# A change to a kernel

A Trainium2 kernel in raw Bass. Each change is traced through the code before it is run; then its result is given, and at the end why.

## The inputs

From the reference program:

~~~python
D_MODEL = 1024
BATCH = 1
SEQ = 512
DEPTH = 2
CHUNK = 64
Q_BLOCK = 128
N_A_LAYERS = DEPTH // 2
N_B_LAYERS = DEPTH - N_A_LAYERS
RWKV_HEAD = 64
RWKV_HEADS = D_MODEL // RWKV_HEAD
DECAY_LORA = 64
ICLR_LORA = 64
GATE_LORA = 160
LNX_EPS = 64e-5
MLA_HEADS = 16
QK_NOPE = 64
QK_ROPE = 32
V_HEAD = 64
Q_LORA = 384
KV_LORA = 256
ROPE_THETA = 10000.0
NEG_INF = -1e30
D_FF = 2816
CONV_W = 3
NORM_EPS = 1e-6
DEPTH_2 = 1
POOL_WIDTH = 512
POOL_WINDOWS = (2, 4, 8, 16)
N_POOL_GROUPS = len(POOL_WINDOWS)
POOL_GROUP = POOL_WIDTH // N_POOL_GROUPS
N_Q_HEADS = 8
N_KV_HEADS = 2
HEAD_DIM = 64
Q_GROUP = N_Q_HEADS // N_KV_HEADS
Q_WIDTH = N_Q_HEADS * HEAD_DIM
KV_WIDTH = N_KV_HEADS * HEAD_DIM
WINDOW = 128
BLOCK = 128
N_BRANCHES = 2
IN_WIDTH = POOL_WIDTH + Q_WIDTH + 2 * KV_WIDTH + N_BRANCHES * D_MODEL
D_FF_2 = ((8 * D_MODEL + 3 * 256 - 1) // (3 * 256)) * 256
EPS = 1e-6
_drawn_inputs = setup_inputs
def setup_inputs(seed=0):
    out = dict(first_inputs(seed))
    for name, value in second_inputs(seed + 1).items():
        if name != "x":
            out[name + "_2"] = value
    return out
def setup_inputs(seed=0):
    import zlib
    import numpy as np
    out = dict(_drawn_inputs(seed))
    spreads = {}
    factors = {'ffn_conv_b': 6.281,
     'a_w1': 8.0,
     'a_w2': 8.0,
     'norm_mix_2': 4.552,
     'pool_scale_2': 5.578,
     'sink_2': 64.0,
     'norm_ffn_2': 2.993}
    for name, (base, spread) in spreads.items():
        noise = np.random.default_rng([zlib.crc32(name.encode()), seed]).standard_normal(out[name].shape)
        drawn = base * np.exp(spread * noise) if base else spread * noise
        out[name] = __import__('jax').numpy.asarray(drawn.astype(out[name].dtype))
    for name, factor in factors.items():
        out[name] = (out[name] * factor).astype(out[name].dtype)
    return out
~~~

## The kernel

This version passes the check below. Parts that the changes do not touch are left out, as marked.

~~~python
from contextlib import ExitStack
import numpy as np
import concourse.bass as bass
from concourse import mybir
F32 = mybir.dt.float32
F32R = mybir.dt.float32r
ALU = mybir.AluOpType
ACT = mybir.ActivationFunctionType
AX = mybir.AxisListType
P = 128
T = 512
D = 1024
DT = D // P
TT = T // P
HEAD = 64
CHUNK = 64
NCH = T // CHUNK
# ... lines 18 to 20 left out
SLOTS = 4
# ... lines 22 to 32 left out
LEVELS = 5
NEG = -1e30
def columns(layout):
    at, out = 0, {}
    for name, n in layout:
        out[name] = (at, n)
        at += n
    return out, at
# ... lines 41 to 51 stand in the diff
def phase_list():
    out = [("r", 8, (8,) * 4), ("k", 8, (8,) * 4), ("v", 8, (8,) * 4), ("lora", 4, (8,) * 4), ("w_o", 8, (8,) * 4)]
    def ffn(tag):
        for p, kt in enumerate(PARTS):
# ... lines 56 to 67 left out
BY_SLOT = ("heads", "mix")
# ... lines 69 to 99 left out
MIXES = {"r": (0, 0, "b"), "k": (1, 1, "a"), "v": (2, 2, "b"), "w1": (3, 3, "a"), "a1": (4, 4, "b"), "g1": (5, 5, "a")}
# ... lines 101 to 130 left out
def build(nc, dram, out_d):
    with ExitStack() as ctx:
# ... lines 133 to 137 left out
        def at(name, shape, offset, dt=F32):
# ... lines 139 to 162 left out
        def const(name, rows=slice(0, P), lo=0, hi=None):
            a, n = CONST[name] if name in CONST else LATE[name]
            return (consts if name in CONST else late)[rows, a + lo:a + (n if hi is None else hi)]
# ... lines 166 to 169 left out
        def tile(buf, j, lo=0, hi=T, rows=slice(0, P)):
            if isinstance(j, int):
                return buf[rows, j, lo:hi]
            return buf[rows, bass.ds(j, 1), lo:hi].rearrange("p a t -> p (a t)")
# ... lines 174 to 180 left out
        def scratch(name, shape=(P, T)):
            return at("rw_" + name, shape, next(rows_free))
        (sig_w, cum, inv_decay, a_gate, k_sq, k_norm, k_clamp, k_inv, kk, a_dec, b_tok, b_dec, k_fac, k_new,
         k_dec, r_dec, rkr, v_s) = (scratch(n) for n in (
             "sig_w cum inv_decay a_gate k_sq k_norm k_clamp k_inv kk a_dec b_tok b_dec k_fac k_new k_dec "
             "r_dec rkr v_s").split())
# ... lines 187 to 193 stand in the diff
        decay = at("decay", [P, NCH, CHUNK + 1], G0)
        lora2 = at("lora2", [P, 3, P], G1)
# ... lines 196 to 202 left out
        v_tok = [at(f"v_tok{p}", [P, TT, HEAD], B0 + 1024 * p) for p in range(2)]
# ... lines 204 to 206 left out
        ends = at("ends", [P, NCH, 1], place(32))
        ZW = T + 2 * PAD
# ... lines 209 to 222 left out
        bank = [ctx.enter_context(nc.psum_tensor(f"bank{b}", [P, T], F32)) for b in range(8)]
        def signals(text):
            return [ctx.enter_context(nc.semaphore(n)) for n in text.split()]
# ... lines 226 to 236 left out
        (lora_loaded, lora_done, prep_step, near_ready, norm_step, ends_copied, sigw_ready, agate_ready, ggate_ready, ksq_ready, vs_ready,
         cum_ready, ksum_ready, knorm_ready, decay_ready, invdec_ready, adec_ready, bdec_ready,
         kdec_ready, rdec_ready, rkr_ready, rkrsum_ready, bonus_ready) = signals(
            "lora_loaded lora_done prep_step near_ready norm_step ends_copied sigw_ready agate_ready ggate_ready ksq_ready vs_ready cum_ready "
            "ksum_ready knorm_ready decay_ready invdec_ready adec_ready bdec_ready kdec_ready rdec_ready "
            "rkr_ready rkrsum_ready bonus_ready")
        (turned, natural, scored, masked, seed_ready, seed_turned, inv_first, off_ready, z_done,
         prod_ready, grown, inv_ready, invt_ready, x_done, x_ready2, wu_done, w_ready, u_ready, tr_done,
         tr_ready, rhat_done, rhat_ready, gain_done, gain_ready, carried, state_ready, y_done, y_ready,
         mean_done, dev_ready, devsq_ready, var_done, ystd_ready, tile_done, z_high, z_low) = signals(
            "turned natural scored masked seed_ready seed_turned inv_first off_ready z_done prod_ready grown "
            "inv_ready invt_ready x_done x_ready2 wu_done w_ready u_ready tr_done tr_ready rhat_done "
            "rhat_ready gain_done gain_ready carried state_ready y_done y_ready mean_done dev_ready "
            "devsq_ready var_done ystd_ready tile_done z_high z_low")
        (rope_term, rope_k, kv_ready, q_nope, q_rope, vtok_done, vtok_ready, s_done, max_ready, bias_ready,
         exp_done, pinv_ready, prob_ready, pt_done, pt_ready, o_done, o_high, o_low) = signals(
            "rope_term rope_k kv_ready q_nope q_rope vtok_done vtok_ready s_done max_ready bias_ready exp_done "
            "pinv_ready prob_ready pt_done pt_ready o_done o_high o_low")
# ... lines 255 to 260 left out
        def half_blocks(ap, lv, odd):
            pairs = ap.rearrange("p (b two s) -> p b two s", two=2, s=2 ** lv)
            return pairs[:, :, odd, :]
        def fixed_wait(eng):
            eng.wait_ge(const_loaded, 32)
# ... lines 266 to 268 left out
        def read_down(act, i, r, c, first=0):
# ... lines 270 to 272 left out
            act.activation(down[:, first + r, :], bank[r][:, :], ACT.Copy).then_inc(bank_free[r], 1)
# ... lines 274 to 279 left out
        def _(sp):
# ... lines 281 to 285 left out
            def load(name):
                def body(i, r, c):
                    n = KS[name][r]
                    src = dram[f"{name}{r}"][bass.ds(i, 1)] if name in BY_SLOT else dram[name][bass.ds(SLOTS * i + r, 1)]
                    sp.wait_ge(w_split[r], c)
                    sp.dma_start(raw[r][:, 0:n, :], src.rearrange("a p k n -> p (a k) n")).then_inc(w_loaded[r], 16)
# ... lines 292 to 328 left out
        def _(pool):
            with pool.Fori(0, DT) as j:
                for lv in range(1, LEVELS + 1):
                    for p in range(2):
                        if lv == 1:
# ... lines 334 to 340 stand in the diff
            def high(name, i, r, c):
                n = KS[name][r]
                act.wait_ge(w_loaded[r], (c + 1) * 16)
                act.wait_ge(unit_done[r], c)
                act.activation(w_hi[r][:, 0:n, :], raw[r][:, 0:n, :], ACT.Copy).then_inc(w_high[r], 1)
# ... lines 346 to 350 left out
            def root_mean(name):
# ... lines 352 to 355 left out
                act.activation(std[:, :], bank[7][:, :], ACT.Sqrt, scale=1.0 / (n * P),
                               bias=const("eps")).then_inc(std_ready, 1)
# ... lines 358 to 383 left out
            def normed(name, dst):
                first, n = NORMED_AT[name]
                for j in range(n):
                    act.wait_ge(normed_tmp, SCALED_AT[name] + j + 1)
                    act.activation(dst[0][:, j, :], tmp[j % 2][:, :], ACT.Copy).then_inc(normed_high, 1)
# ... lines 389 to 393 left out
            def mix_high_of(phase, j, par):
                q, _, dst = MIXES[phase]
                act.wait_ge(mix_tmp, j + (q * DT + 1))
                act.activation(tile(opnd[dst][0], j), tmp[par][:, :], ACT.Copy).then_inc(mix_high, 1)
# ... lines 398 to 423 left out
            def read_lora(i, r, c):
                act.wait_ge(unit_done[r], c + 1)
                rows = (slice(0, 64), slice(64, P), slice(0, P), slice(0, G_REST))[r]
                dst = (lora_wa, lora_wa, lora_g0, lora_g1)[r]
# ... lines 428 to 435 left out
            def prep_inputs(q):
                act.wait_ge(lora_loaded, q * 32 + 32)
                act.activation(k_sq[:, :], tile(k_t, q), ACT.Square, scale=tv("k_k")).then_inc(ksq_ready, 1)
                act.activation(v_s[:, :], tile(v_t, q), ACT.Copy).then_inc(vs_ready, 1)
# ... lines 440 to 447 left out
            def prep_decay(q, first=False):
# ... lines 449 to 451 left out
                c3 = cum[:, :].rearrange("p (c t) -> p c t", c=NCH)
                act.activation(decay[:, :, 1:CHUNK + 1], c3, ACT.Exp, scale=-DECAY_C).then_inc(decay_ready, 1)
                act.activation(inv_decay[:, :], cum[:, :], ACT.Exp, scale=DECAY_C).then_inc(invdec_ready, 1)
                gate_there = act.to_reg(q * 3 + 3)
                fixed_wait(act)
                act.wait_ge(lora_done, gate_there)
                act.wait_ge(vs_ready, q + 1)
                act.activation(tile(v_t, q), bank[3][:, :], ACT.Copy).then_inc(ggate_ready, 1)
            def natural_copy(q, n):
                b, dst = ((0, a_nat), (1, b_nat), (2, k_nat), (3, v_nat))[n]
                act.wait_ge(turned, q * 4 + (n + 1))
                act.activation(dst[:, :, :], bank[b][:, :].rearrange("p (c n) -> p c n", c=TT), ACT.Copy)\
                    .then_inc(natural, 1)
# ... lines 465 to 475 stand in the diff
            def deviation_root(j):
                act.wait_ge(var_done, j + 1)
                act.activation(y_std[:, :], bank[7][:, :], ACT.Sqrt, bias=const("lnx_eps")).then_inc(ystd_ready, 1)
            def core(j, ahead=True):
# ... lines 480 to 486 stand in the diff
                        act.activation(x_nat[:, :, :], bank[7][:, :].rearrange("p (c n) -> p c n", c=TT), ACT.Copy)\
                            .then_inc(x_ready2, 1)
                    if ahead:
                        if lv == 1:
                            if not isinstance(j, int):
# ... lines 492 to 500 left out
                act.activation(w_nat[:, :, :], bank[4][:, :].rearrange("p (c n) -> p c n", c=TT), ACT.Copy)\
# ... lines 502 to 523 left out
            for j in range(DT):
                act.activation(opnd["a"][0][:, j, :], z_t[:, j, :], ACT.Copy).then_inc(z_high, 1)
# ... lines 526 to 568 left out
            def head(i, r, c):
                p = r // 2
                act.wait_ge(unit_done[r], c + 1)
                if r % 2 == 0:
                    act.activation(kf[p][0:NOPE, :], bank[r][0:NOPE, :], ACT.Copy).then_inc(kv_ready, 1)
                    act.activation(v_tr[p][NOPE:P, :], bank[r][NOPE:P, :], ACT.Copy).then_inc(bank_free[r], 1)
                else:
                    act.activation(qf[p][0:NOPE, :], bank[r][0:NOPE, :], ACT.Copy).then_inc(q_nope, 1)
                if r == SLOTS - 1:
                    attend(i)
            def attend(i):
                for p in range(2):
                    act.wait_ge(vtok_done, i * 2 + (p + 1))
                    act.activation(v_tok[p][:, :, :], bank[6 + p][:, 0:TT * HEAD].rearrange("p (c n) -> p c n", c=TT),
                                   ACT.Copy).then_inc(vtok_ready, 1)
# ... lines 584 to 663 left out
        def _(dve):
# ... lines 665 to 681 left out
            def residual(name, gain, tag=None):
                for j in range(DT):
# ... lines 684 to 687 left out
                    dve.tensor_tensor(x[:, j, :], x[:, j, :], tmp[j % 2][:, :], ALU.add).then_inc(x_ready, 1)
# ... lines 689 to 708 left out
            def mix_tmp_of(phase, j, par):
                q, which, _ = MIXES[phase]
                dve.wait_ge(mix_base, j + (q * DT + 1))
                dve.scalar_tensor_tensor(tmp[par][:, :], tile(hp, j, 0, T), column(vecs, VEC["mu"][0] + which * DT, j),
                                         sq[par][:, :], ALU.mult, ALU.add).then_inc(mix_tmp, 1)
            def mix_low_of(phase, j, par):
                q, _, dst = MIXES[phase]
# ... lines 716 to 738 left out
            dve.tensor_scalar(omu[:, :], vecs[:, mu0:mu0 + 48], -1.0, 1.0, ALU.mult, ALU.add).then_inc(omu_ready, 1)
# ... lines 740 to 758 left out
            def chunks(buf):
                return buf[:, :].rearrange("p (c t) -> p c t", c=NCH)
            def halves(buf, h):
                return buf[:, h:NCH:2, :]
            def halves_of(b):
                return bank[b][:, 0:TT * HEAD].rearrange("p (c n) -> p c n", c=TT)
            def quads(b):
                return bank[b][:, :].rearrange("p (c n) -> p c n", c=TT)
# ... lines 767 to 773 stand in the diff
                dve.wait_ge(lora_loaded, q * 32 + 32)
                dve.tensor_scalar(omka, tv("k_a"), -1.0, 1.0, ALU.mult, ALU.add).then_inc(prep_step, 1)
# ... lines 776 to 781 left out
            def prep_cum(q):
                dve.wait_ge(sigw_ready, q + 1)
                dve.tensor_tensor_scan(cum[:, :], const("scan"), sig_w[:, :], 0.0, ALU.mult, ALU.add)\
                    .then_inc(cum_ready, 1)
            def prep_factor(q):
                dve.wait_ge(agate_ready, q + 1)
                dve.wait_ge(prep_step, step(q, "omka"))
                dve.tensor_scalar(k_fac[:, :], a_gate[:, :], tv("k_a"), omka, ALU.mult, ALU.add).then_inc(prep_step, 1)
# ... lines 790 to 815 left out
            def prep_r(q):
                dve.wait_ge(decay_ready, q + 1)
                dve.tensor_tensor(chunks(r_dec), tile(r_t, q).rearrange("p (c t) -> p c t", c=NCH),
                                  decay[:, :, 1:CHUNK + 1], ALU.mult).then_inc(rdec_ready, 1)
# ... lines 820 to 824 left out
            def masks(q):
                dve.wait_ge(decay_ready, q + 1)
                dve.tensor_copy(ends[:, :, :], decay[:, :, CHUNK:CHUNK + 1]).then_inc(ends_copied, 1)
# ... lines 828 to 843 stand in the diff
                dve.wait_ge(ystd_ready, j + 1)
                dve.reciprocal(y_rstd[:, :], y_std[:, :]).then_inc(norm_step, 1)
# ... lines 846 to 848 left out
                dve.tensor_scalar(y_dev[:, :], y_n[:, :], vec("lnx_w", j), vec("lnx_b", j), ALU.mult, ALU.add)\
# ... lines 850 to 852 left out
                dve.tensor_tensor(y_n[:, :], y_dev[:, :], tile(k_t, j), ALU.add).then_inc(norm_step, 1)
# ... lines 854 to 856 left out
            def core(j, ahead=True):
                q = j + 1
                for lv in range(1, LEVELS + 1):
                    if ahead and lv == 4:
                        prep_cum(q)
                    for p in range(2):
                        b = 4 - 4 * p
# ... lines 864 to 876 stand in the diff
                        elif ahead and lv == 2 and p == 1:
# ... lines 878 to 892 left out
                dve.tensor_copy(u_nat[:, :, :], quads(5)).then_inc(u_ready, 1)
# ... lines 894 to 896 left out
                half = const("ident_half").unsqueeze(1).broadcast_to([P, TT, HEAD])
# ... lines 898 to 904 stand in the diff
                dve.wait_ge(ends_copied, j + 1)
                for h in range(2):
                    dve.tensor_tensor(halves(gain, h), halves_of(6 + h),
# ... lines 908 to 914 stand in the diff
                    dve.wait_ge(carried, j * (NCH - 2) + ch)
                    dve.scalar_tensor_tensor(states[:, ch + 1, :], bank[ch % 2][:, 0:HEAD], ends[:, ch, 0:1],
                                             gain[:, ch, :], ALU.mult, ALU.add).then_inc(state_ready, 1)
# ... lines 918 to 950 left out
            def ffn(tag):
                for p, kt in enumerate(PARTS):
                    hidden = HIDDEN_AT[tag] + sum(PARTS[:p])
                    def gate_up(i, r, c):
                        h = 2 * i + (hidden + r // 2)
                        if r % 2 == 0:
# ... lines 957 to 969 left out
                            dve.scalar_tensor_tensor(gconv[:, :], gpad[:, 1:T + 1], column(vecs, base + 1, 4 * ft),
                                                     gconv[:, :], ALU.mult, ALU.add).then_inc(conv0, 1)
                            dve.wait_ge(conv0, h + 1)
                            dve.scalar_tensor_tensor(gconv[:, :], gpad[:, 0:T], column(vecs, base, 4 * ft),
                                                     gconv[:, :], ALU.mult, ALU.add).then_inc(conv_done, 1)
# ... lines 975 to 986 left out
                    def read_down_proj(i, r, c):
                        t = SLOTS * i + r
                        dst = tile(x if tag == "f2" else m, t)
                        dve.wait_ge(unit_done[r], c + 1)
                        if p == 0 and tag != "f2":
                            dve.tensor_copy(dst, bank[r][:, :]).then_inc(bank_free[r], 1)
# ... lines 993 to 1084 left out
            for g, w in enumerate(POOL_W):
                src, length = z2[:, g, :], ZW
                k = 1
                while k < w:
                    dst = win[(wins + 0) % 2]
# ... lines 1090 to 1093 left out
                    src, length, k = dst, length - k, 2 * k
# ... lines 1095 to 1110 left out
            with dve.Fori(0, 4) as j:
                def biased(t):
                    p, n, o = t % 2, t // 2, 8 * (t % 4)
                    lo, hi = max(n - 1, 0), min(n + 2, TT)
# ... lines 1115 to 1148 left out
            def mix(i, r, c):
# ... lines 1150 to 1154 left out
                if r == SLOTS - 1:
                    for s in (2, 3):
                        dve.wait_ge(bank_free[s], i + (START["mix"][s] + 1))
                    dve.tensor_tensor(tmp[0][:, :], gates[2][:, :], gates[3][:, :], ALU.add).then_inc(merged_tmp, 1)
# ... lines 1159 to 1162 left out
            def add_out(i, r, c):
                t = SLOTS * i + r
                dve.wait_ge(unit_done[r], c + 1)
                dve.tensor_tensor(tile(x, t), tile(x, t), bank[r][:, :], ALU.add).then_inc(bank_free[r], 1)
# ... lines 1167 to 1177 left out
        def _(pe):
            def dense(name, operand, ready=None, then=None, norm_of=None, norm_in=None):
                def body(i, r, c):
                    hi, lo = operand(r)
# ... lines 1182 to 1218 left out
            for phase in ("r", "k", "v"):
                q, _, src = MIXES[phase]
                dense(phase, lambda r: opnd[src], lambda r, k: pe.wait_ge(mix_low, q * DT + k + 1))
# ... lines 1222 to 1224 left out
            HP = [slice(0, HEAD), slice(HEAD, P)]
            def cols(c, n=P):
                return slice(c * n, (c + 1) * n)
            def key_norms(q):
                pe.wait_ge(ksq_ready, q + 1)
                pe.matmul(bank[7][:, :], const("head_ones"), k_sq[:, :], start=True, stop=True).then_inc(ksum_ready, 1)
# ... lines 1231 to 1240 left out
                    .then_inc(lora_done, 1)
            def bonus_sums(q):
                pe.wait_ge(agate_ready, q + 1)
                pe.wait_ge(rkr_ready, q + 1)
                pe.matmul(bank[7][:, :], const("head_ones"), rkr[:, :], start=True, stop=True).then_inc(rkrsum_ready, 1)
            def turn(b, src):
                for c in range(TT):
                    mm = pe.transpose(bank[b][:, cols(c)], src[:, cols(c)], const("ident"))
                mm.then_inc(turned, 1)
            def front(q, last=None):
                for b, signal, src in ((0, adec_ready, a_dec), (1, bdec_ready, b_dec), (2, kdec_ready, k_dec)):
                    pe.wait_ge(signal, q + 1)
                    turn(b, src)
                pe.wait_ge(vs_ready, q + 1)
                pe.wait_ge(bonus_ready, q + 1)
                if last is not None:
                    mean_of(last)
                pe.wait_ge(ggate_ready, q + 1)
                turn(3, v_s)
                pe.wait_ge(rdec_ready, q + 1)
                for p, n in SCORES:
                    left, right = ((b_dec, a_dec), (b_dec, r_dec), (k_dec, a_dec), (k_dec, r_dec))[n]
                    if (p, n) == (1, 0):
                        if last is not None:
                            variance_of(last)
                        pe.wait_ge(natural, q * 4 + 4)
# ... lines 1267 to 1282 stand in the diff
                pe.matmul(bank[7][:, :], const("head_mean"), y_sq[:, :], start=True, stop=True).then_inc(var_done, 1)
            def core(j, ahead=True):
                q = j + 1
                for lv in range(1, LEVELS + 1):
                    for p in range(2):
                        b = 4 - 4 * p
                        pe.wait_ge(off_ready, j * 2 * LEVELS + (2 * (lv - 1) + p + 1))
                        if lv == 1:
                            pe.wait_ge(inv_first, j * 2 + (p + 1))
# ... lines 1292 to 1305 stand in the diff
                        pe.wait_ge(prod_ready, j * 2 * LEVELS + (2 * (lv - 1) + p + 1))
                        if lv > 1:
# ... lines 1308 to 1319 stand in the diff
                        key_norms(q)
                        decay_product(q)
                    elif ahead and lv == 2:
                        rate_product(q)
                    elif ahead and lv == 3:
                        gate_product(q)
                    elif ahead and lv == 5:
                        bonus_sums(q)
                pe.wait_ge(invt_ready, j * 2 * LEVELS + 2 * LEVELS)
                pe.wait_ge(x_ready2, j + 1)
# ... lines 1330 to 1337 stand in the diff
                for h in range(2):
                    for c in range(TT):
                        for p in range(2):
                            mm = pe.matmul(bank[1 - h][HP[p], cols(c, HEAD)], w_nat[HP[h], c, HP[p]],
# ... lines 1342 to 1349 stand in the diff
                if ahead:
                    pe.wait_ge(bonus_ready, q + 1)
                for h in range(2):
                    for c in range(TT):
                        for p in range(2):
                            dst = bank[6 + h][HP[p], cols(c, HEAD)]
                            pe.matmul(dst, b_nat[HP[h], c, HP[p]], u_nat[HP[h], c, HP[p]], start=True, stop=False,
                                      skip_group_check=True)
                            mm = pe.matmul(dst, k_nat[HP[h], c, HP[p]], v_nat[HP[h], c, HP[p]], start=False, stop=True,
                                           skip_group_check=True)
# ... lines 1360 to 1375 stand in the diff
                        before_chunk = pe.to_reg(j * (NCH - 2) + (ch - 1)) if ahead else (NCH - 2) * j + ch - 1
                        fixed_wait(pe)
                        pe.wait_ge(state_ready, before_chunk)
                    before = gain if ch == 1 else states
                    at_ch = 0 if ch == 1 else ch
                    if ch < NCH - 1:
                        for p in range(2):
                            mm = pe.matmul(bank[ch % 2][HP[p], 0:HEAD], trans[HP[p], cols(ch, HEAD)],
# ... lines 1384 to 1391 stand in the diff
            decay_product(0)
# ... lines 1393 to 1404 left out
            def ffn(tag):
                for p, kt in enumerate(PARTS):
# ... lines 1407 to 1420 left out
            def attend(i, r):
                if r != SLOTS - 1:
                    return
                for p in range(2):
                    fixed_wait(pe)
# ... lines 1426 to 1432 left out
                def scores(t):
# ... lines 1434 to 1440 left out
                    pe.matmul(bank[4 + p][:, 0:n], qf[p][0:QK, cols(b)], kf[p][0:QK, 0:n], start=True, stop=False,
                              skip_group_check=True)
                    pe.matmul(bank[4 + p][:, cols(b)], const("mask_q", slice(0, 1)), const("mask_k", slice(0, 1)),
                              start=False, stop=True, skip_group_check=True).then_inc(s_done, 1)
# ... lines 1445 to 1484 left out
            with pe.Fori(0, 4) as j:
                pe.wait_ge(q2_copied, j + 1)
                pe.wait_ge(ya_low, j)
                def scores2(t):
                    p, n = t % 2, t // 2
                    lo, hi = max(n - 1, 0), min(n + 2, TT)
# ... lines 1491 to 1494 left out
                def weighted(t):
                    p, n = t % 2, t // 2
                    lo, hi = max(n - 1, 0), min(n + 2, TT)
# ... lines 1498 to 1523 left out
def constants():
    out = {"consts": np.zeros((P, NCONST), np.float32), "late": np.zeros((P, NLATE), np.float32)}
    def put(name, value):
        a, n = CONST[name] if name in CONST else LATE[name]
        out["consts" if name in CONST else "late"][:, a:a + n] = np.asarray(value, np.float64).reshape(-1, n)
    i = np.arange(P)
    s, t = i[:, None], i[None, :]
    put("eps", NORM_EPS)
    put("lnx_eps", LNX_EPS)
    put("slope", -(2.0 ** -np.arange(1.0, 9.0))[None])
    put("ones", np.ones((P, P)))
    same_head = s // HEAD == t // HEAD
    put("head_ones", same_head)
# ... lines 1537 to 1544 stand in the diff
    ang = np.arange(T)[None, :] * (1.0 / 10000.0 ** (np.arange(0, ROPE, 2) / ROPE))[:, None]
    cossin = np.zeros((P, T))
    cossin[NOPE:QK] = np.tile(np.cos(ang), (2, 1))
    cossin[QK:] = np.concatenate([-np.sin(ang), np.sin(ang)])
    put("cossin", cossin)
    dist = np.abs(i[:, None] - np.arange(3 * P)[None, :] + P).astype(np.float64)
    put("absdist", np.where(dist <= P, dist, 1e30))
    count = []
    for w in POOL_W:
        pos = np.arange(T)
        n = np.clip(pos + w // 2, 0, T) - np.clip(pos - w // 2, 0, T)
        count += [n[:PAD], n[T - PAD:]]
    put("inv_count", 1.0 / np.concatenate(count)[None])
    put("mask_q", (i < CHUNK)[None])
# ... lines 1559 to 1624 left out
def kernel(**inputs):
# ... lines 1626 to 1629 left out
    dram = {n: nc.dram_tensor(f"in_{n}", a.shape, F32, kind="ExternalInput").ap() for n, a in arrays.items()}
# ... lines 1631 to 1635 left out
~~~

## The check

Each version is built for the chip and then run in the instruction-level simulator with its race detector on. The run must end, and the outputs must be finite and agree with the reference within bounds. A version can fail by a data race, a semaphore race, a deadlock, NaN or inf, wrong values, a read of memory that it has not written, or a refusal by the build. The simulator fills memory that was never written with NaN and refuses most reads of bytes that still belong to an earlier tile.

## Change 1, to the kernel above

~~~diff
--- before.py
+++ after.py
@@ -41,11 +41,13 @@
 VEC, NVEC = columns([("norm_g", 64), ("mu", 48), ("kv_norm", 8), ("kv_a_norm", 2), ("q_norm", 3), ("norm_mix", 8),
                      ("norm_ffn", 8), ("norm_final", 8), ("pool_scale", 4), ("sink", 8), ("lnx_w", 8), ("lnx_b", 8), ("conv", 2 * FT * 4)])
 CONST, NCONST = columns([("eps", 1), ("lnx_eps", 1), ("slope", 8), ("ones", P), ("head_ones", P), ("head_mean", P),
-                         ("ident", P), ("ident_half", HEAD), ("strict", P), ("incl", P), ("level", (LEVELS + 1) * P),
-                         ("scan", T)])
+                         ("ident", P), ("ident_half", HEAD), ("strict", HEAD), ("incl", HEAD),
+                         ("level", (LEVELS + 1) * HEAD), ("scan", T)])
 LATE, NLATE = columns([("cossin", T), ("absdist", 3 * P), ("inv_count", 4 * 2 * PAD), ("mask_q", P), ("mask_k", P)])
 PREP_STEPS = ("omka", "kclamp", "kinv0", "kinv1", "kinv2", "kinv3", "kfac", "knew", "kk", "btok")
 TILE_VECS = ("w0", "a0", "k_k", "k_a", "r_k")
+RHAT_BANKS = (2, 4)
+Y_BANKS = (3, 5)
 SCORES = ((0, 0), (0, 1), (0, 2), (1, 0), (1, 1), (1, 2), (1, 3), (0, 3))
 def step(j, name, steps=PREP_STEPS):
     return j * len(steps) + (steps.index(name) + 1)
@@ -187,7 +189,7 @@
         a_nat, b_nat, k_nat, v_nat, x_nat, w_nat, u_nat = (
             scratch(n, (P, TT, P)) for n in "a_nat b_nat k_nat v_nat x_nat w_nat u_nat".split())
         ab, rb, ak, rk, inv, inv_t, off, prod = (
-            [scratch(f"{n}{p}", (P, TT, P)) for p in range(2)] for n in "ab rb ak rk inv inv_t off prod".split())
+            [scratch(f"{n}{p}", (P, TT, HEAD)) for p in range(2)] for n in "ab rb ak rk inv inv_t off prod".split())
         trans, r_hat, states = scratch("trans"), scratch("r_hat"), scratch("states", (P, NCH, HEAD))
         gain = scratch("gain", (P, NCH, HEAD))
         y_t, y_dev, y_sq, y_std, y_rstd, y_n = sig_w, cum, k_sq, k_norm, k_clamp, k_inv
@@ -334,7 +336,7 @@
                             pool.wait_ge(masked, j * 8 + (SCORES.index((p, 0)) + 1))
                         else:
                             pool.wait_ge(z_done, j * 2 * LEVELS + 2 * (lv - 2) + p + 1)
-                        mask = const("level", lo=lv * P, hi=(lv + 1) * P).unsqueeze(1).broadcast_to([P, TT, P])
+                        mask = const("level", lo=lv * HEAD, hi=(lv + 1) * HEAD).unsqueeze(1).broadcast_to([P, TT, HEAD])
                         pool.tensor_tensor(off[p][:, :, :], ab[p][:, :, :], mask, ALU.mult).then_inc(off_ready, 1)
         @block.scalar
         def _(act):
@@ -465,11 +467,14 @@
             def seed_copies(q):
                 for p in range(2):
                     act.wait_ge(seed_turned, q * 2 + (p + 1))
-                    act.activation(inv[p][:, :, :], bank[4 - 4 * p][:, :].rearrange("p (c n) -> p c n", c=TT), ACT.Copy)\
+                    act.activation(inv[p][:, :, :], bank[4 - 4 * p][:, 0:TT * HEAD].rearrange("p (c n) -> p c n", c=TT), ACT.Copy)\
                         .then_inc(inv_first, 1)
             def copy_output(j):
                 act.wait_ge(y_done, j + 1)
-                act.activation(y_t[:, :], bank[3][:, :], ACT.Copy).then_inc(y_ready, 1)
+                for h, b in enumerate(Y_BANKS):
+                    act.activation(y_t[:, :].rearrange("p (c t) -> p c t", c=NCH)[:, h:NCH:2, :],
+                                   bank[b][:, 0:TT * CHUNK].rearrange("p (c t) -> p c t", c=TT), ACT.Copy)\
+                        .then_inc(y_ready, 1)
             def deviation(j):
                 act.wait_ge(dev_ready, j + 1)
                 act.activation(y_sq[:, :], y_dev[:, :], ACT.Square).then_inc(devsq_ready, 1)
@@ -480,7 +485,7 @@
                 for lv in range(1, LEVELS + 1):
                     for p in range(2):
                         act.wait_ge(z_done, j * 2 * LEVELS + (2 * (lv - 1) + p + 1))
-                        act.activation(prod[p][:, :, :], bank[4 - 4 * p][:, :].rearrange("p (c n) -> p c n", c=TT),
+                        act.activation(prod[p][:, :, :], bank[4 - 4 * p][:, 0:TT * HEAD].rearrange("p (c n) -> p c n", c=TT),
                                        ACT.Copy).then_inc(prod_ready, 1)
                     if lv == 1:
                         act.wait_ge(x_done, j + 1)
@@ -767,7 +772,7 @@
             def flat(buf):
                 return buf[:, :, :].rearrange("p c n -> p (c n)")
             def each(name, lo=0, hi=None):
-                return const(name, lo=lo, hi=hi).unsqueeze(1).broadcast_to([P, TT, P])
+                return const(name, lo=lo, hi=hi).unsqueeze(1).broadcast_to([P, TT, HEAD])
             def quarter(buf, n):
                 return buf[:, n * P:(n + 1) * P]
             def prep_mix(q):
@@ -828,16 +833,16 @@
                 for i, (p, n) in enumerate(SCORES):
                     dst, mask = ((ab, "strict"), (rb, "incl"), (ak, "strict"), (rk, "incl"))[n]
                     dve.wait_ge(scored, q * 8 + (i + 1))
-                    dve.tensor_tensor(dst[p][:, :, :], quads(4 - 4 * p + n), each(mask), ALU.mult).then_inc(masked, 1)
+                    dve.tensor_tensor(dst[p][:, :, :], halves_of(4 - 4 * p + n), each(mask), ALU.mult).then_inc(masked, 1)
                     if n == 0:
                         dve.wait_ge(masked, q * 8 + (i + 1))
-                        dve.tensor_tensor(prod[p][:, :, :], ab[p][:, :, :], each("level", 0, P), ALU.mult)\
+                        dve.tensor_tensor(prod[p][:, :, :], ab[p][:, :, :], each("level", 0, HEAD), ALU.mult)\
                             .then_inc(near_ready, 1)
                         dve.wait_ge(near_ready, q * 2 + (p + 1))
-                        dve.tensor_tensor(inv_t[p][:, :, :], prod[p][:, :, :], each("ident"), ALU.add)\
+                        dve.tensor_tensor(inv_t[p][:, :, :], prod[p][:, :, :], each("ident_half"), ALU.add)\
                             .then_inc(seed_ready, 1)
             def deviation(j):
-                dve.wait_ge(y_ready, j + 1)
+                dve.wait_ge(y_ready, j * 2 + 2)
                 dve.wait_ge(mean_done, j + 1)
                 dve.tensor_tensor(y_dev[:, :], y_t[:, :], bank[7][:, :], ALU.subtract).then_inc(dev_ready, 1)
             def gated_output(j):
@@ -864,13 +869,13 @@
                         if lv < LEVELS:
                             dve.wait_ge(grown, j * (4 * LEVELS - 2) + (4 * (lv - 1) + 2 * p + 1))
                             even = half_blocks(flat(inv[p]), lv, 0)
-                            dve.tensor_tensor(even, half_blocks(bank[b + 1][:, :], lv, 0), even, ALU.add)\
+                            dve.tensor_tensor(even, half_blocks(bank[b + 1][:, 0:TT * HEAD], lv, 0), even, ALU.add)\
                                 .then_inc(inv_ready, 1)
                             dve.wait_ge(grown, j * (4 * LEVELS - 2) + (4 * (lv - 1) + 2 * p + 2))
                         else:
                             dve.wait_ge(grown, j * (4 * LEVELS - 2) + (4 * (lv - 1) + p + 1))
                         odd = half_blocks(flat(inv_t[p]), lv, 1)
-                        dve.tensor_tensor(odd, half_blocks(bank[b + 2][:, :], lv, 1), odd, ALU.add)\
+                        dve.tensor_tensor(odd, half_blocks(bank[b + 2][:, 0:TT * HEAD], lv, 1), odd, ALU.add)\
                             .then_inc(invt_ready, 1)
                         if ahead and lv == 1 and p == 1:
                             prep_mix(q)
@@ -898,7 +903,9 @@
                 for h in range(2):
                     dve.tensor_tensor(halves(chunks(trans), h), halves_of(1 - h), half, ALU.add).then_inc(tr_ready, 1)
                 dve.wait_ge(rhat_done, j + 1)
-                dve.tensor_tensor(r_hat[:, :], bank[2][:, :], r_dec[:, :], ALU.add).then_inc(rhat_ready, 1)
+                for h, b in enumerate(RHAT_BANKS):
+                    dve.tensor_tensor(halves(chunks(r_hat), h), halves_of(b), halves(chunks(r_dec), h), ALU.add)\
+                        .then_inc(rhat_ready, 1)
                 if ahead:
                     prep_k(q)
                 dve.wait_ge(gain_done, j + 1)
@@ -908,7 +915,7 @@
                                       halves(ends, h)[:, :, 0:1].broadcast_to([P, TT, HEAD]), ALU.mult)\
                         .then_inc(gain_ready, 1)
                 if ahead:
-                    dve.wait_ge(rhat_ready, j + 1)
+                    dve.wait_ge(rhat_ready, j * 2 + 2)
                     prep_r(q)
                 dve.wait_ge(gain_ready, j * 2 + 2)
                 for ch in range(1, NCH - 1):
@@ -1267,16 +1274,20 @@
                     if last is not None and (p, n) == (0, 3):
                         pe.wait_ge(ystd_ready, last + 1)
                     for c in range(TT):
-                        mm = pe.matmul(bank[4 - 4 * p + n][:, cols(c)], left[HP[p], cols(c)], right[HP[p], cols(c)],
-                                       start=True, stop=True)
+                        for h in range(2):
+                            chunk = cols(2 * c + h, CHUNK)
+                            mm = pe.matmul(bank[4 - 4 * p + n][HP[h], cols(c, CHUNK)], left[HP[p], chunk],
+                                           right[HP[p], chunk], start=True, stop=True)
                     mm.then_inc(scored, 1)
                 for p in range(2):
                     pe.wait_ge(seed_ready, q * 2 + (p + 1))
                     for c in range(TT):
-                        mm = pe.transpose(bank[4 - 4 * p][:, cols(c)], inv_t[p][:, c, :], const("ident"))
+                        for h in range(2):
+                            mm = pe.matmul(bank[4 - 4 * p][HP[h], cols(c, HEAD)], inv_t[p][HP[h], c, :],
+                                           const("ident_half", HP[h]), start=True, stop=True)
                     mm.then_inc(seed_turned, 1)
             def mean_of(j):
-                pe.wait_ge(y_ready, j + 1)
+                pe.wait_ge(y_ready, j * 2 + 2)
                 pe.matmul(bank[7][:, :], const("head_mean"), y_t[:, :], start=True, stop=True).then_inc(mean_done, 1)
             def variance_of(j):
                 pe.wait_ge(devsq_ready, j + 1)
@@ -1292,14 +1303,17 @@
                         else:
                             pe.wait_ge(inv_ready, j * 2 * (LEVELS - 1) + (2 * (lv - 2) + p + 1))
                         for c in range(TT):
-                            mm = pe.matmul(bank[b][:, cols(c)], off[p][:, c, :], inv[p][:, c, :], start=True, stop=True)
+                            for h in range(2):
+                                mm = pe.matmul(bank[b][HP[h], cols(c, HEAD)], off[p][HP[h], c, :], inv[p][HP[h], c, :],
+                                               start=True, stop=True)
                         mm.then_inc(z_done, 1)
                     if lv == 1:
                         pe.wait_ge(masked, j * 8 + 8)
                         for c in range(TT):
                             for p in range(2):
-                                mm = pe.matmul(bank[7][:, c * P + p * HEAD:c * P + (p + 1) * HEAD], ak[p][:, c, :],
-                                               v_nat[:, c, HP[p]], start=True, stop=True)
+                                for h in range(2):
+                                    mm = pe.matmul(bank[7][HP[h], cols(2 * c + p, HEAD)], ak[p][HP[h], c, :],
+                                                   v_nat[HP[h], c, HP[p]], start=True, stop=True)
                         mm.then_inc(x_done, 1)
                     for p in range(2):
                         b = 4 - 4 * p
@@ -1308,12 +1322,16 @@
                             pe.wait_ge(invt_ready, j * 2 * LEVELS + (2 * (lv - 2) + p + 1))
                         if lv < LEVELS:
                             for c in range(TT):
-                                mm = pe.matmul(half_blocks(bank[b + 1][:, cols(c)], lv, 0), inv_t[p][:, c, :],
-                                               half_blocks(prod[p][:, c, :], lv, 0), start=True, stop=True)
+                                for h in range(2):
+                                    mm = pe.matmul(half_blocks(bank[b + 1][HP[h], cols(c, HEAD)], lv, 0),
+                                                   inv_t[p][HP[h], c, :], half_blocks(prod[p][HP[h], c, :], lv, 0),
+                                                   start=True, stop=True)
                             mm.then_inc(grown, 1)
                         for c in range(TT):
-                            mm = pe.matmul(half_blocks(bank[b + 2][:, cols(c)], lv, 1), prod[p][:, c, :],
-                                           half_blocks(inv_t[p][:, c, :], lv, 1), start=True, stop=True)
+                            for h in range(2):
+                                mm = pe.matmul(half_blocks(bank[b + 2][HP[h], cols(c, HEAD)], lv, 1),
+                                               prod[p][HP[h], c, :], half_blocks(inv_t[p][HP[h], c, :], lv, 1),
+                                               start=True, stop=True)
                         mm.then_inc(grown, 1)
                     if ahead and lv == 1:
                         pe.wait_ge(x_ready2, j + 1)
@@ -1330,8 +1348,9 @@
                 for b, src in ((4, a_nat), (5, x_nat)):
                     for c in range(TT):
                         for p in range(2):
-                            mm = pe.matmul(bank[b][:, c * P + p * HEAD:c * P + (p + 1) * HEAD], inv_t[p][:, c, :],
-                                           src[:, c, HP[p]], start=True, stop=True)
+                            for h in range(2):
+                                mm = pe.matmul(bank[b][HP[h], cols(2 * c + p, HEAD)], inv_t[p][HP[h], c, :],
+                                               src[HP[h], c, HP[p]], start=True, stop=True)
                     mm.then_inc(wu_done, 1)
                 fixed_wait(pe)
                 pe.wait_ge(w_ready, j + 1)
@@ -1342,8 +1361,10 @@
                                            b_nat[HP[h], c, HP[p]], start=True, stop=True)
                 mm.then_inc(tr_done, 1)
                 for c in range(TT):
-                    for p in range(2):
-                        mm = pe.matmul(bank[2][HP[p], cols(c)], w_nat[:, c, HP[p]], rb[p][:, c, :], start=True, stop=True)
+                    for h in range(2):
+                        for p in range(2):
+                            mm = pe.matmul(bank[RHAT_BANKS[h]][HP[p], cols(c, CHUNK)], w_nat[HP[h], c, HP[p]],
+                                           rb[p][HP[h], c, :], start=True, stop=True)
                 mm.then_inc(rhat_done, 1)
                 fixed_wait(pe)
                 pe.wait_ge(u_ready, j + 1)
@@ -1360,16 +1381,16 @@
                 mm.then_inc(gain_done, 1)
                 if ahead:
                     pe.wait_ge(ggate_ready, q + 1)
-                for p in range(2):
+                for src, scores in ((u_nat, rb), (v_nat, rk)):
                     for c in range(TT):
-                        pe.matmul(bank[3][HP[p], cols(c)], u_nat[:, c, HP[p]], rb[p][:, c, :], start=(c == 0),
-                                  stop=False, skip_group_check=True)
-                    for c in range(TT):
-                        pe.matmul(bank[3][HP[p], cols(c)], v_nat[:, c, HP[p]], rk[p][:, c, :], start=False,
-                                  stop=False, skip_group_check=True)
+                        for h in range(2):
+                            for p in range(2):
+                                pe.matmul(bank[Y_BANKS[h]][HP[p], cols(c, CHUNK)], src[HP[h], c, HP[p]],
+                                          scores[p][HP[h], c, :], start=(c == 0 and src is u_nat), stop=False,
+                                          skip_group_check=True)
                 fixed_wait(pe)
                 pe.wait_ge(tr_ready, j * 2 + 2)
-                pe.wait_ge(rhat_ready, j + 1)
+                pe.wait_ge(rhat_ready, j * 2 + 2)
                 pe.wait_ge(gain_ready, j * 2 + 2)
                 for ch in range(1, NCH):
                     if ch > 1:
@@ -1384,8 +1405,8 @@
                                            before[HP[p], at_ch, :], start=True, stop=True)
                         mm.then_inc(carried, 1)
                     for p in range(2):
-                        mm = pe.matmul(bank[3][HP[p], cols(ch, CHUNK)], before[HP[p], at_ch, :],
-                                       r_hat[HP[p], cols(ch, CHUNK)], start=False, stop=(ch == NCH - 1),
+                        mm = pe.matmul(bank[Y_BANKS[ch % 2]][HP[p], cols(ch // 2, CHUNK)], before[HP[p], at_ch, :],
+                                       r_hat[HP[p], cols(ch, CHUNK)], start=False, stop=(ch >= NCH - 2),
                                        skip_group_check=True)
                 mm.then_inc(y_done, 1)
             key_norms(0)
@@ -1537,8 +1558,9 @@
     put("head_mean", same_head / HEAD)
     put("ident", np.eye(P))
     put("ident_half", np.tile(np.eye(HEAD), (2, 1)))
-    put("strict", same_head & (s < t))
-    put("incl", same_head & (s <= t))
+    s, t = s % HEAD, t[:, :HEAD]
+    put("strict", s < t)
+    put("incl", s <= t)
     level = [(s // (2 * b) == t // (2 * b)) & (s // b % 2 == 0) & (t // b % 2 == 1) for b in 2 ** np.arange(LEVELS + 1)]
     put("level", np.concatenate(level, 1))
     put("scan", (np.arange(T) % CHUNK != 0)[None])
~~~

### Trace

1. Hunks in diff order.
- Tables: "strict", "incl" and each "level" block become HEAD=64 wide. `RHAT_BANKS = (2, 4)` and `Y_BANKS = (3, 5)` are new.
- Scratch: ab, rb, ak, rk, inv, inv_t, off, prod become [128,4,64].
- Pool: the level mask is cut at 64 columns.
- ACT: `seed_copies` and the prod copy read 256 columns. `copy_output` reads banks 3 and 5 in two instructions, so y_ready gains 2 per tile.
- DVE: `each` is 64 wide, `masks` reads `halves_of`, the identity is "ident_half", and `deviation` waits for y_ready at 2j+2. Growth adds read half blocks of 256 columns. r_hat is two adds, so rhat_ready gains 2 per tile.
- PE: scores, seed turn, z, x, grown, w/u, r_hat and y are split by chunk parity h. The waits follow the new counts.
- `constants()`: s and t are redefined before strict, incl and level.

2. Constants. `s, t = s % HEAD, t[:, :HEAD]` evaluates its right side first: s is [128,1] holding 0..63 twice, and t is [1,64]. "strict" is then (128,64), which `reshape(-1, 64)` accepts. "level" concatenates six (128,64) blocks into 384 columns, equal to (5+1)*64. The largest level has b=32 and compares `s // 64`, always 0, so it pairs the lower half with the upper half of one chunk. `same_head`, "head_ones" and "head_mean" use the old s and t, above the reassignment. The printed entries after "level" do not use s or t; lines from 1559 on are unseen.

3. Is the packed layout consistent? A pair c of chunks was a 128x128 block-diagonal matrix. Now chunk 2c+h occupies partitions HP[h], columns 64c..64c+63. For p=1, n=2, c=3, h=1: left is k_dec[64:128, 448:512], right is a_dec on the same range, and the output is bank[2][64:128, 192:256]. `halves_of(2)` reads columns 0..255 of all partitions, and every one was written by the eight matmuls. The dropped quadrants were masked to zero before, so later products lose only zeros.

4. Seed. inv_t = prod + `each("ident_half")`; "ident_half" is `np.tile(np.eye(HEAD), (2, 1))`, an identity in each half. The turn became `matmul(..., inv_t[p][HP[h], c, :], const("ident_half", HP[h]))`, which gives inv_t.T for that half. `rows` is the second parameter of `const`, so the slice selects partitions. Both operands start on partition 64h, as the output does. seed_turned fires on the last of eight matmuls; the Trainium skill's TensorE page states that matmuls complete in program order.

5. Growth. At lv=1, `half_blocks` of 64 columns has s=2, b=16; at lv=4, s=16, b=2; at lv=5, s=32, b=1, and only the odd part is used. The DVE flattens 256 columns; blocks of 4 to 64 columns divide 64, so no block crosses a c boundary. For lv=5 the DVE operand is [128,4,32], and PE writes 32 columns at 64c+32 for each c. The loops add no increments: grown still counts 18 per tile, z_done 10 and invt_ready 10. Those existing waits still meet their targets.

6. x, w and u. `cols(2 * c + p, HEAD)` starts at 128c+64p, the old column. x uses ak[p][HP[h], c, :] with v_nat[HP[h], c, HP[p]]: contraction over s inside the chunk, output t on HP[h]. All 512 columns by 128 partitions are covered, so x_nat, w_nat and u_nat read only written bytes.

7. r_hat uses bank 4 for h=1. Is bank 4 free? It holds w, which ACT copies into w_nat, and PE has `pe.wait_ge(w_ready, j + 1)` before these matmuls. Bank 2 was last read by the p=1 inv_t add, closed by the wait on invt_ready at 2*LEVELS past the tile base. DVE then reads banks 2 and 4 while PE works on 6, 7, 3 and 5. Later PE writes to 2 and 4 follow `pe.wait_ge(rhat_ready, j * 2 + 2)`. For j=0 the target is 2; for j=7 it is 16, against 16 increments. The DVE wait before `prep_r`, which overwrites r_dec, has the same target.

8. Does the r_hat addition land in the right columns? `halves(chunks(r_hat), h)` takes chunks h, h+2, h+4, h+6, and `halves_of(b)` takes c=0..3. Chunk 2c+h matches. One operand is PSUM and one SBUF, legal for VectorE.

9. y uses bank 5. u lies there until DVE copies it: `u_nat ... quads(5)` raises u_ready, and `pe.wait_ge(u_ready, j + 1)` stands before the gain matmuls and y. Bank 3 keeps its ggate_ready wait under `ahead`. The next writer of bank 5 is score (0,1) in `front`; `mean_of(last)` waits for y_ready 2j+2 before that, and before `turn(3, v_s)`.

10. Written bits. At src=u_nat, c=0, each (h,p) issues `start=True` once, clearing bits of bank Y_BANKS[h] in the two quadrants of HP[p]. For c=1..3 start is False on cleared bits, so it overwrites; the v_nat pass then adds. No second start touches either bank. In the state loop ch=1 goes to bank 5 columns 0..63, ch=2 to bank 3 columns 64..127, and ch=7 to bank 5 columns 192..255. Chunk 0 has no carried state, as before. stop is set at ch=6 and ch=7, one per bank.

11. Do row tiles meet in one bank and quadrant? r_hat and the first y passes give each h its own bank. x, z, grown and w/u are diagonal, row h to column h, in different quadrants, like the existing carry `bank[ch % 2][HP[p]]` from `trans[HP[p]]`. One crossover exists: bank 5 partitions 0..63 last receive row tile 64 (h=1, p=0, c=3), then at ch=1 row tile 0 (p=0). The PSUM page says software must keep different row tiles from writing one bank at once. The intervening waits on tr_ready, rhat_ready and gain_ready concern other banks and can already be met; the two ch=1 carry matmuls into bank 1 also lie between. On the chip overlap is therefore not excluded by a semaphore. PE issue order and the stated in-order start and completion do order the accumulations, which a detector working on queue order would accept. This stays a residual risk, not an established race.

12. Output copy. y_done fires on ch=7's p=1 matmul, after all writes to banks 3 and 5. ACT writes even then odd chunks of y_t; `mean_of` and `deviation` wait for both increments. y_t aliases sig_w; its reader `prep_cum(q)` runs on DVE at lv 4, and the following invt_ready additions feed the PE waits that lead to y_done. Sole increments come from ACT, so no foreign increment can meet the wait. Any y_ready or rhat_ready waiter in omitted lines cannot be seen.

13. Space. Every altered table and scratch tile shrinks, and the count of `next(rows_free)` calls is the same. Pool's operands are all SBUF with shape [128,4,64].

14. Weighing: no printed line yields a wrong index, count or unwritten read. The riskiest new access is y in bank 5, protected from u by the u_ready wait and from the next scores by the y_ready wait in `mean_of`. The row-tile crossover of step 11 ranks as the only candidate failure, a possible PSUM conflict. The forecast is a pass.

Verdict before the run: it passes the check (chance of passing: 84 in 100).

### Result

The version failed with a data race.

~~~text
PsumBankConflict: PSUM bank conflict (core 0): PE WRITE(bank5) and the earlier PE WRITE(bank5) both use PSUM bank 5, partitions 0-31, and nothing orders them: the earlier instruction is PE instruction #1155 and engine PE is only synchronized with PE instructions through #1124. PSUM collision: two Tensor Engine matmuls from different row tiles (stationary operands at SBUF partitions 64 and 0, tiling mode 64x64) write the same PSUM bank quadrant (partitions 0-63 and 0-63) without ordering. The PE array runs different row tiles of one tiling mode concurrently; on trn2 this is NRT error 1004 (PSUM_COLLISION) at 4 or more fp32 columns per matmul and silently wrong sums at 1-2 columns.
Prior Instruction I-8690 :  PE Matmult out=[dt.float32@bank5_set+192:[[512, 64], [1, 64]]] in=[dt.float32@rw_rk0_120_set+16576:[[256, 64], [1, 64]], dt.float32@rw_v_nat_110_set+33152:[[512, 64], [1, 64]]] start_tensor_calc=False stop_tensor_calc=False tile_size=(64, 64) tile_position=(64, 0) 
Current Instruction I-8698 :  PE Matmult out=[dt.float32@bank5_set:[[512, 64], [1, 64]]] in=[dt.float32@rw_r_hat_131_set+64:[[512, 64], [1, 64]], dt.float32@rw_gain_133_set:[[512, 64], [1, 64]]] start_tensor_calc=False stop_tensor_calc=False tile_size=(64, 64) tile_position=(0, 0) 
~~~

## Trying a fix

Step 11 found this crossover: I-8690 is `rk1`'s predecessor pass, `rk0` at tile_position (64, 0), and I-8698 is the ch=1 `r_hat` matmul at (0, 0), both in bank5. Bank 3 has the mirror case at ch=2, p=1. One PE wait on the last score-pass matmul orders both.

~~~diff
--- before.py
+++ after.py
@@ -246,9 +246,9 @@
          prod_ready, grown, inv_ready, invt_ready, x_done, x_ready2, wu_done, w_ready, u_ready, tr_done,
          tr_ready, rhat_done, rhat_ready, gain_done, gain_ready, carried, state_ready, y_done, y_ready,
-         mean_done, dev_ready, devsq_ready, var_done, ystd_ready, tile_done, z_high, z_low) = signals(
+         mean_done, dev_ready, devsq_ready, var_done, ystd_ready, tile_done, z_high, z_low, y_summed) = signals(
             "turned natural scored masked seed_ready seed_turned inv_first off_ready z_done prod_ready grown "
             "inv_ready invt_ready x_done x_ready2 wu_done w_ready u_ready tr_done tr_ready rhat_done "
             "rhat_ready gain_done gain_ready carried state_ready y_done y_ready mean_done dev_ready "
-            "devsq_ready var_done ystd_ready tile_done z_high z_low")
+            "devsq_ready var_done ystd_ready tile_done z_high z_low y_summed")
         (rope_term, rope_k, kv_ready, q_nope, q_rope, vtok_done, vtok_ready, s_done, max_ready, bias_ready,
          exp_done, pinv_ready, prob_ready, pt_done, pt_ready, o_done, o_high, o_low) = signals(
@@ -1386,8 +1386,10 @@
                         for h in range(2):
                             for p in range(2):
-                                pe.matmul(bank[Y_BANKS[h]][HP[p], cols(c, CHUNK)], src[HP[h], c, HP[p]],
-                                          scores[p][HP[h], c, :], start=(c == 0 and src is u_nat), stop=False,
-                                          skip_group_check=True)
+                                mm = pe.matmul(bank[Y_BANKS[h]][HP[p], cols(c, CHUNK)], src[HP[h], c, HP[p]],
+                                               scores[p][HP[h], c, :], start=(c == 0 and src is u_nat), stop=False,
+                                               skip_group_check=True)
+                mm.then_inc(y_summed, 1)
                 fixed_wait(pe)
+                pe.wait_ge(y_summed, j + 1)
                 pe.wait_ge(tr_ready, j * 2 + 2)
                 pe.wait_ge(rhat_ready, j * 2 + 2)
~~~

The last `v_nat` matmul raises `y_summed` once per tile, and PE waits for j + 1 before the state loop, so every score-pass write to banks 3 and 5 has completed. The state loop itself keeps row tile p on partitions `HP[p]`. PE alone increments the semaphore, so no deadlock or semaphore race follows. What remains is the unseen total of semaphores and a later conflict that the first one hid; the printed handovers of the other banks all have waits. Chance of passing: 86 in 100.

The patched version passed the check.

The run confirms that one wait on `y_summed` clears the reported conflict; the patched version was not run on a chip. The patch cures the fault. It gives up overlap of the ch=1 carry matmuls into bank 1 with the end of the inner loop. "`rk1`'s predecessor pass" is wrong: `rk0` and `rk1` alternate in one `v_nat` pass. The wait orders both pairs, though `state_ready` at ch=2 already orders the one in bank 3.

## Why change 1 failed

By the PSUM page of the Trainium skill, different row tiles may not access one bank at once, and software must synchronize them. After the change the h=1, p=0 matmuls of the inner y loop write bank 5 partitions 0..63 from row tile 64, and the ch=1, p=0 matmul then writes the same partitions from row tile 0. The three older waits before the state loop reach back no further than the gain matmuls, so nothing orders the two. Before the change the inner matmuls read all 128 rows, so they were not 64-row tiles. On a chip each matmul's 64 fp32 columns exceed the 4 from which the page gives error 1004.

The trace in hindsight. Step 11 found the pair and quoted the rule, then set it aside because a detector "working on queue order would accept" the order. In-order start and completion does not prevent overlap: the TensorE page has matmuls on different row tiles starting about 4 ns apart. Tracing what `gain_ready` implies, namely only `gain_done`, shows that no wait before ch=1 covers the inner y loop, and the two carry matmuls between add none. Step 14 ranked this as the only candidate failure and still forecast a pass.

Step 11's "One crossover exists" is false: bank 3 partitions 64..127 last receive row tile 0 (h=0, p=1, c=3), then at ch=2 row tile 64 (p=1). That pair was ordered before the repair, because the `state_ready` wait at ch=2 follows `carried` from the ch=1 carry matmuls, which complete after the inner loop. The patched version therefore needed its wait for bank 5 alone.

The recounts in step 5 (18, 10 and 10) hold.

To carry over. When a full-height matmul is split into row tiles, check each later matmul of the same tiling mode that writes the same PSUM bank and quadrant from another row tile for a wait or an explicit drain that covers the earlier one; PE issue order does not count.
